# A change to a kernel

A Trainium2 kernel in Tile for eight cores. Each change is traced through the code before it is run; then its result is given, and at the end why.

## The inputs

From the reference program:

~~~python
D_MODEL = 1024
BATCH = 1
SEQ = 1024
DEPTH = 1
GLA_HEADS = 4
GLA_V = D_MODEL // 2
GLA_DV = GLA_V // GLA_HEADS
GLA_DK = GLA_DV // 2
GLA_QK = GLA_HEADS * GLA_DK
GLA_GATE_RANK = 16
GLA_GATE_NORMALIZER = 16.0
HGRN_HEADS = 4
HGRN_V = D_MODEL - GLA_V
HGRN_DV = HGRN_V // HGRN_HEADS
HGRN_DK = 128
HGRN_K = HGRN_HEADS * HGRN_DK
MIX_WIDTH = GLA_V + HGRN_V
CHUNK = 64
D_FF = 4 * D_MODEL
N_MOD = 6
EPS = 1e-6
IN_SPLITS = (GLA_QK, GLA_QK, GLA_V, GLA_GATE_RANK, GLA_V,
             HGRN_K, HGRN_K, HGRN_V, HGRN_V)
IN_WIDTH = sum(IN_SPLITS)
IN_OFFSETS = [int(o) for o in np.cumsum(IN_SPLITS)[:-1]]
kernel_name = "hymba_style_gla_hgrn2_adaln_layer"
_drawn_inputs = setup_float32
def setup_float32(seed: int = 0) -> dict:
    key = jax.random.key(0)
    ks = jax.random.split(key, 14)
    nrm = jax.random.normal
    f32 = jnp.float32
    return {
        "x": nrm(ks[0], (BATCH, SEQ, D_MODEL), f32),
        "c": nrm(ks[1], (BATCH, D_MODEL), f32),
        "w_ada": nrm(ks[2], (DEPTH, D_MODEL, N_MOD * D_MODEL), f32) * (D_MODEL ** -0.5),
        "b_ada": nrm(ks[3], (DEPTH, N_MOD * D_MODEL), f32) * 0.02,
        "w_in": nrm(ks[4], (DEPTH, D_MODEL, IN_WIDTH), f32) * (D_MODEL ** -0.5),
        "gla_gate_w2": nrm(ks[5], (DEPTH, GLA_GATE_RANK, GLA_QK), f32) * (GLA_GATE_RANK ** -0.5),
        "gla_gate_b2": nrm(ks[6], (DEPTH, GLA_QK), f32) * 0.02,
        "gla_norm_g": 1.0 + 0.02 * nrm(ks[7], (DEPTH, GLA_DV), f32),
        "hgrn_lb_logits": nrm(ks[8], (DEPTH + 1, HGRN_K), f32) * 0.1,
        "hgrn_norm_g": 1.0 + 0.02 * nrm(ks[9], (DEPTH, HGRN_DV), f32),
        "w_out": nrm(ks[10], (DEPTH, MIX_WIDTH, D_MODEL), f32) * (MIX_WIDTH ** -0.5),
        "w_mlp1": nrm(ks[11], (DEPTH, D_MODEL, D_FF), f32) * (D_MODEL ** -0.5),
        "w_mlp2": nrm(ks[12], (DEPTH, D_FF, D_MODEL), f32) * (D_FF ** -0.5),
        "final_norm_g": 1.0 + 0.02 * nrm(ks[13], (D_MODEL,), f32),
    }
def setup_float32(seed=0):
    import zlib
    import numpy as np
    out = dict(_drawn_inputs(seed))
    spreads = {}
    factors = {'gla_gate_b2': 8.0,
     'gla_norm_g': 8.0,
     'hgrn_lb_logits': 8.0,
     'hgrn_norm_g': 8.0,
     'final_norm_g': 2.838}
    for name, (base, spread) in spreads.items():
        noise = np.random.default_rng([zlib.crc32(name.encode()), seed]).standard_normal(out[name].shape)
        drawn = base * np.exp(spread * noise) if base else spread * noise
        out[name] = __import__('jax').numpy.asarray(drawn.astype(out[name].dtype))
    for name, factor in factors.items():
        out[name] = (out[name] * factor).astype(out[name].dtype)
    return out
def setup_inputs():
    return {k: jnp.asarray(v).astype(jnp.bfloat16) for k, v in setup_float32(0).items()}
~~~

## The kernel

This version passes the check below. Parts that the changes do not touch are left out, as marked.

~~~python
import ml_dtypes
import numpy as np
import concourse.bass as bass
import concourse.tile as tile
from concourse import mybir
from concourse.expressions import smax, smin
from concourse.libnrt import get_dma_mask_from_physical, logical_to_physical_core_id
from concourse.replica_groups import PhysicalAddress
from contextlib import ExitStack
F32 = mybir.dt.float32
BF16 = mybir.dt.bfloat16
ACT = mybir.ActivationFunctionType
ALU = mybir.AluOpType
AX = mybir.AxisListType
ENG = mybir.EngineType
ALL = ("core_a", "core_b", "hbm")
GROUPS = [list(range(8))]
EPS = 1e-6
def input_shard_spec():
    return {
        "c": (None, ALL),
        "w_ada": (None, ALL, None),
    }
def _core_table():
    tab = np.zeros((8, 128, 8), np.float32)
    for r in range(8):
        h = float(r >= 4)
        g = 1.0 - h
        tab[r, :, 0] = h
        tab[r, :, 1] = g
        tab[r, :, 3] = -h
        tab[r, :, 4] = np.log(1.0 if h else 0.25)
        tab[r, :, 6] = 1.0 if h else 1.0 / 16.0
        tab[r, :, 7] = -tab[r, :, 6]
    return tab
def kernel(tc, ins, outs):
# ... lines 37 to 52 left out
    odd = pid % 2
    def at(v, hi):
        return nc.s_assert_within(v, 0, hi)
    with ExitStack() as st:
        per = st.enter_context(tc.tile_pool(name="per", bufs=1))
        psA = st.enter_context(tc.tile_pool(name="psA", bufs=1, space=bass.MemoryType.PSUM))
        early = per
        def bank(nm, tag, dt=F32):
            return psA.tile([128, 512 if dt == F32 else 1024], dt, name=nm, tag=tag)
        def ptile(sh, dt, nm, **kw):
            return per.tile(list(sh), dt, name=nm, **kw)
# ... lines 64 to 67 left out
        prx = [ptile([128, 8, 64], F32, f"prx{h}") for h in range(2)]
        xT = [[ptile([128, 8, 4, 64], BF16, f"xT{h}{b}") for b in range(2)] for h in range(2)]
        every = [ptile([128, 8, (512, 256, 256)[q]], BF16, f"every{q}") for q in range(3)]
        ones = ptile([128, 128], BF16, "ones")
# ... lines 72 to 75 left out
        ms.enter_context(tc.manual_schedule(engines={ENG.PE, ENG.Activation, ENG.DVE, ENG.SP, ENG.Pool}))
        xo = ptile([128, 1024], BF16, "xo")
        nc.sync.dma_start(out=xo[0:64, :], in_=x[0, bass.ds(at(pid * 64, 448), 64), :])
        nc.gpsimd.dma_start(out=xo[64:128, :], in_=x[0, bass.ds(at(pid * 64 + 512, 960), 64), :])
        cst = ptile([128, 192], BF16, "cst")
        nc.sync.dma_start(out=cst[:], in_=cst_d[:, :])
        ident, mask = cst[:, 0:128], cst[:, 128:192]
        c_t = ptile([128, 1], BF16, "c_t")
        nc.sync.dma_start(out=c_t[:], in_=c[0, :].rearrange("(p o) -> p o", o=1))
# ... lines 85 to 88 left out
        tab = ptile([128, 8], F32, "tab")
        nc.gpsimd.dma_start(out=tab[:], in_=core_tab[bass.ds(pid, 1), :, :].rearrange("o p f -> (o p) f"))
        w2t = ptile([128, 128], BF16, "w2t")
        lrT = ptile([128, 8, 128], BF16, "lrT")
        b2t = ptile([1, 128], BF16, "b2t")
        nc.gpsimd.memset(w2t[:], 0.0)
        nc.gpsimd.memset(b2t[:], 0.0)
        nc.gpsimd.memset(lrT[:], 0.0)
        nc.gpsimd.dma_start(out=w2t[0:16, 0:64], in_=w2g[0, :, bass.ds(at(hd * 64, 192), 64)])
        nc.gpsimd.dma_start(out=b2t[:, 0:64], in_=b2g[:, bass.ds(at(hd * 64, 192), 64)])
        bada_t = ptile([48, 128], BF16, "bada_t")
        nc.gpsimd.dma_start(out=bada_t[:], in_=b_ada[0, :].rearrange("(j p) -> j p", p=128))
        cx = ExitStack()
        cc = cx.enter_context(tc.collective(
            replica_groups=GROUPS, shared_outs=[mg0[:], mg1[:], mT[0][:], mT[1][:], *(t[:] for p in xT for t in p),
                                               *(t[:, 1] for t in h2x), *(t[:] for t in prx), *(e[:] for e in every)], sems=15))
        big = []
        def after(i, j, why):
            tc.add_manual_dep(
                i.ins, j.ins.name,
                mybir.DependencyInfo(mybir.DependencyClass.Sync, mybir.DependencyReason.DATA), reason=why)
        def load(dst, src, depth=3):
            i = nc.sync.dma_start(out=dst, in_=src)
            big.append(i)
            if len(big) > depth:
                after(i, big[-1 - depth], "limit the loads in flight")
            return i
        def wcols(off, n):
            return w_in[0, :, bass.ds(at(off, 3600 - n), n)].rearrange("(k p) f -> p k f", p=128)
        wz = ptile([128, 8, 128], BF16, "wz")
        wq = ptile([128, 8, 128], BF16, "wq")
        wv = ptile([128, 8, 128], BF16, "wv")
        wg = ptile([128, 8, 128], BF16, "wg")
        nc.sync.dma_start(out=wz[:], in_=wcols(pid * 128 + 1552, 128))
        lbl = ptile([128, 2], BF16, "lbl")
        ng = ptile([128, 2], BF16, "ng")
        for i in range(2):
            nc.sync.dma_start(
                out=lbl[:, i:i + 1],
                in_=ins["hgrn_lb_logits"][i, bass.ds(at(hd * 128, 384), 128)].rearrange("(p o) -> p o", o=1))
        nc.sync.dma_start(out=ng[:, 0:1], in_=ins["gla_norm_g"][0, :].rearrange("(p o) -> p o", o=1))
        nc.sync.dma_start(out=ng[:, 1:2], in_=ins["hgrn_norm_g"][0, :].rearrange("(p o) -> p o", o=1))
        flagH, flagG = tab[:, 0:1], tab[:, 1:2]
        epsc = ptile([128, 1], F32, "epsc")
        nc.vector.memset(epsc[:], EPS)
        nc.scalar.preload_act_table_set("natural_log_exp_and_others")
        xs = ptile([128, 2], F32, "xs")
        sj = ptile([128, 1024], BF16, "sj")
        ct = ptile([128, 1], F32, "ct")
        nc.scalar.activation(sj[:, 0:512], xo[:, 0:512], ACT.Square, accum_out=xs[:, 0:1])
        nc.vector.scalar_tensor_tensor(sj[:, 512:], xo[:, 512:], 1.0, xo[:, 512:], ALU.mult, ALU.mult, accum_out=xs[:, 1:2])
        xr = ptile([128, 1], F32, "xr")
        nc.vector.tensor_tensor(xr[:], xs[:, 0:1], xs[:, 1:2], ALU.add)
        nc.scalar.activation(ct[:], c_t[:], ACT.Exp, scale=-1.0)
        nc.scalar.activation(xr[:], xr[:], ACT.Ln, scale=1.0 / 1024, bias=epsc[:])
        nc.scalar.activation(xr[:], xr[:], ACT.Exp, scale=-0.5)
        nc.vector.tensor_scalar(ct[:], ct[:], 1.0, None, op0=ALU.add)
        nc.vector.reciprocal(ct[:], ct[:])
        cs = ptile([128, 1], BF16, "cs")
        nc.vector.tensor_tensor(cs[:], c_t[:], ct[:], ALU.mult)
        xn = ptile([128, 1024], BF16, "xn")
        nc.vector.tensor_scalar(xn[:], xo[:], xr[:], None, op0=ALU.mult)
        def dummies(n):
            wm = bank(f"wm{len(warmed)}", "p2")
            warmed.append(n)
            for i in range(n):
                nc.tensor.matmul(wm[:, 0:128], ones[:], ones[:], start=True, stop=True)
        warmed = []
        dummies(50)
        pst = bank("pst", "p0", BF16)
        ptv = pst[:].rearrange("p (k c) -> p k c", k=8)
        for k in range(8):
            nc.tensor.transpose(ptv[:, k, :], xn[:, k * 128:(k + 1) * 128], ident)
        xnT = [ptile([128, 8, 64], BF16, f"xnT{h}") for h in range(2)]
        nc.vector.tensor_copy(xnT[0][:], ptv[:, :, 0:64])
        psm = bank("psm", "p4")
        for j in range(16):
            nc.tensor.matmul(psm[:, j:j + 1], wa0[:, j * 128:(j + 1) * 128], cs[:], start=True, stop=True)
        pslr = bank("pslr", "p3", BF16)
        plv = pslr[:].rearrange("p (k c) -> p k c", k=8)
        for k in range(8):
            nc.tensor.transpose(plv[0:16, k, :], wlr[:, k, :], ident)
        nc.scalar.copy(lrT[0:16, 0:4], plv[0:16, 0:4])
        nc.scalar.copy(lrT[0:16, 4:8], plv[0:16, 4:8])
        mp0 = ptile([128, 16], F32, "mp0")
        mp_i = nc.vector.tensor_copy(mp0[:], psm[:, 0:16])
        nc.vector.tensor_scalar(w2t[:], w2t[:], flagG, None, op0=ALU.mult)
        inc = cc.remote_dma_broadcast_einops(mg0[:], mp0[:], remote_sem=cc.sems[0], repeat="R p f -> S p R f")
        cc.wait_inc(cc.sems[0], inc, acquire=[mg0[:]])
        def x_send(h):
            for b in range(2):
                inc = cc.remote_dma_broadcast_einops(
                    xT[h][b][:].rearrange("p r k c -> p r (k c)"), xnT[h][:, b * 4:b * 4 + 4, :].rearrange("p k c -> p (k c)"),
                    remote_sem=cc.sems[4 + 2 * h + b], repeat="R p f -> S p R f")
                cc.wait_inc(cc.sems[4 + 2 * h + b], inc, acquire=[xT[h][b][:]])
        x_send(0)
        psb = bank("psb", "p5", BF16)
        nc.tensor.transpose(psb[:, 0:48], bada_t[:], ident[0:48, 0:48])
        bad = ptile([128, 48], F32, "bad")
        nc.vector.tensor_copy(bad[:], psb[:, 0:48])
        identH = ptile([128, 128], BF16, "identH")
        nc.vector.tensor_scalar(identH[:], ident, flagH, None, op0=ALU.mult)
        dummies(3)
        wze = ptile([128, 8, 128], BF16, "wze")
        for hh in range(2):
            psz = bank(f"psz{hh}", f"p{6 + hh}")
            dummies(2 * hh)
            pzv = psz[:].rearrange("p (k c) -> p k c", k=4)
            for k in range(4):
                nc.tensor.matmul(pzv[:, k, :], lrT[:, hh * 4 + k, :], w2t[:], start=(k == 0), stop=False)
            nc.tensor.matmul(psz[:], identH[:], wz[:, hh * 4:hh * 4 + 4, :].rearrange("p k c -> p (k c)"), start=False, stop=True)
            nc.scalar.copy(wze[:, hh * 4:hh * 4 + 4, :], pzv)
        mod0 = ptile([128, 16], F32, "mod0")
        nc.vector.tensor_reduce(mod0[:], mg0[:].rearrange("p r j -> p j r"), axis=AX.X, op=ALU.add)
        nc.vector.tensor_tensor(mod0[:], mod0[:], bad[:, 0:16], ALU.add)
        m_i = nc.vector.tensor_scalar(mod0[:, 8:16], mod0[:, 8:16], 1.0, None, op0=ALU.add)
        xoT = ptile([128, 8, 128], BF16, "xoT")
        pso = bank("pso", "p1", BF16)
        pov = pso[:].rearrange("p (k c) -> p k c", k=8)
        for k in range(8):
            nc.tensor.transpose(pov[:, k, :], xo[:, k * 128:(k + 1) * 128], ident)
        dummies(2)
        nc.vector.tensor_scalar(b2t[:], b2t[:], tab[0:1, 1:2], None, op0=ALU.mult)
        ones1 = ptile([1, 512], BF16, "ones1")
        nc.vector.memset(ones1[:], 1.0)
        scz = []
        for h in range(2):
            z = ptile([128, 4, 128], BF16, f"scz{h}")
            nc.vector.memset(z[:], 0.0)
            scz.append(z)
        def wqcols(off):
            return wcols(pid * 64 + mx * 64 + off, 64)
        i_ld = load(wq[:, :, 0:64], wqcols(g * 1296), depth=9)
        after(i_ld, mp_i, "behind the gather")
        load(wq[:, :, 64:128], wqcols(g * 1104 + 256), depth=9)
        load(wv[:], wcols(pid * 128 + g * 1552 + 512, 128), depth=9)
        i_wg = load(wg[:], wcols(pid * 128 + g * 1536 + 1040, 128), depth=9)
        grow = ptile([128, 512], BF16, "grow")
        for b in range(2):
            nc.sync.dma_start(
                out=grow[b * 64:(b + 1) * 64, :],
                in_=ins["final_norm_g"][b * 512:(b + 1) * 512].rearrange("(o f) -> o f", o=1).to_broadcast([64, 512]))
        wa1 = []
        for i in range(2):
            t = ptile([128, 2048], BF16, f"wa1_{i}")
            load(t[:], w_ada[0, :, 2048 + i * 2048:4096 + i * 2048])
            wa1.append(t)
        wo = [ptile([128, 4, 1024], BF16, f"wo{i}", tag=f"wo{i}") for i in range(2)]
        for i in range(4):
            load(wo[i // 2][:, (i % 2) * 2:(i % 2) * 2 + 2, :], w_out[0, i * 256:(i + 1) * 256, :].rearrange("(k p) f -> p k f", p=128))
        xm = [[ptile([128, 4, 512], BF16, f"xm{h}{b}") for b in range(2)] for h in range(2)]
        def x_mod(h, b, on_pool=(), which=range(4)):
            for i in which:
                k = b * 4 + i
                d = xm[h][b][:, i, :].rearrange("p (r c) -> p r c", r=8)
                if i == 3:
                    nc.scalar.activation(d, xT[h][b][:, :, i, :], ACT.Identity, scale=mod0[:, 8 + k:9 + k], bias=mod0[:, k:k + 1])
                else:
                    eng = nc.gpsimd if i in on_pool else nc.vector
                    eng.tensor_scalar(d, xT[h][b][:, :, i, :], mod0[:, 8 + k:9 + k], mod0[:, k:k + 1], op0=ALU.mult, op1=ALU.add)
        k4 = ptile([128, 8], F32, "k4")
        lb, ck, ab, nck, gain = (k4[:, i:i + 1] for i in range(5))
        def consts():
            lf32 = ptile([128, 2], F32, "lf32")
            nc.vector.tensor_copy(lf32[:], lbl[:])
            lm = ptile([128, 1], F32, "lm")
            nc.vector.tensor_tensor(lm[:], lf32[:, 0:1], lf32[:, 1:2], ALU.max)
            nc.vector.tensor_scalar(lf32[:], lf32[:], lm[:], None, op0=ALU.subtract)
            nc.scalar.activation(lf32[:], lf32[:], ACT.Exp)
            gf = ptile([128, 2], F32, "gf")
            nc.vector.tensor_copy(gf[:], ng[:])
            nc.vector.tensor_tensor(gf[:, 0:1], gf[:, 0:1], flagG, ALU.mult)
            nc.vector.scalar_tensor_tensor(gain, gf[:, 1:2], flagH, gf[:, 0:1], ALU.mult, ALU.add)
            ls = ptile([128, 1], F32, "ls")
            nc.vector.tensor_tensor(ls[:], lf32[:, 0:1], lf32[:, 1:2], ALU.add)
            nc.vector.reciprocal(ls[:], ls[:])
            nc.vector.scalar_tensor_tensor(lb, lf32[:, 0:1], ls[:], flagH, ALU.mult, ALU.mult)
            nc.vector.scalar_tensor_tensor(ck, lf32[:, 1:2], ls[:], flagH, ALU.mult, ALU.mult)
            nc.vector.tensor_tensor(ab, lb, flagG, ALU.add)
            nc.vector.tensor_scalar(nck, ck, -1.0, None, op0=ALU.mult)
        zp, qp, gp, vp = [None] * 2, [None] * 2, [None] * 2, [None] * 2
        def proj(w, h, nm, tag, bias=None, at=None):
            ps = bank(f"ps_{nm}{h}", tag)
            for k in range(8):
                nc.tensor.matmul(ps[:], w[:, k, :], xm[h][k // 4][:, k % 4, :], start=(k == 0), stop=(k == 7 and bias is None))
                if at is not None and k in at:
                    at[k]()
            if bias is not None:
                nc.tensor.matmul(ps[:], bias[:], ones1[:], start=False, stop=True)
            return ps
        def proj_v(h, rows, tag):
            if rows[0] == 0:
                vp[h] = bank(f"vp{h}", tag)
            for r in rows:
                for k in range(8):
                    nc.tensor.matmul(vp[h][:, r * 128:(r + 1) * 128], xm[h][k // 4][:, k % 4, r * 128:(r + 1) * 128], wv[:, k, :], start=(k == 0), stop=(k == 7))
        def sb(nm, h, dt=BF16, sh=(128, 512)):
            return ptile(sh, dt, f"{nm}{h}")
        SG, W, WG, LF, CUM, EP, EM, RHO, QR, KR, KT, V, U = ([None, None] for _ in range(13))
        mids = ptile([128, 17], F32, "mids")
        def z_a(h):
            SG[h] = sb("sg", h, F32)
            W[h] = sb("w", h, F32)
            nc.scalar.activation(SG[h][:], zp[h][:], ACT.Abs)
            def exp():
                nc.scalar.activation(SG[h][:], SG[h][:], ACT.Exp, scale=-1.0)
            def ln():
                nc.scalar.activation(SG[h][:], SG[h][:], ACT.Ln, bias=1.0)
            return exp, ln
        def z_w(h):
            nc.vector.scalar_tensor_tensor(W[h][:], zp[h][:], 0.0, SG[h][:], ALU.min, ALU.subtract)
        def z_b(h):
            LF[h] = sb("lf", h, F32)
            nc.scalar.activation(SG[h][:], W[h][:], ACT.Exp)
            nc.scalar.activation(LF[h][:], SG[h][:], ACT.Ln, scale=ck, bias=ab)
        def z_wg(h):
            WG[h] = sb("wgt", h, F32)
            nc.vector.tensor_scalar(WG[h][:], W[h][:], flagG, None, op0=ALU.mult)
        def z_scan(h):
            CUM[h] = sb("cum", h, F32)
            init = 0.0 if h == 0 else CUM[0][:, 511:512]
            nc.vector.tensor_tensor_scan(CUM[h][:], LF[h][:], WG[h][:], init, ALU.add, ALU.add)
            cv = CUM[h][:].rearrange("p (n c) -> p n c", c=64)
            mid = cv[:, :, 31:32]
            nc.gpsimd.tensor_copy(mids[:, 1 + h * 8:9 + h * 8].unsqueeze(2), mid)
            RHO[h] = sb("rho", h, F32, (128, 8))
            lo = 1 - h
            nc.gpsimd.tensor_tensor(RHO[h][:, lo:8], mids[:, 1 + h * 8 + lo:9 + h * 8], mids[:, h * 8 + lo:8 + h * 8], ALU.subtract)
        def z_sub(h, lo=0, n=512):
            cv = CUM[h][:, lo:lo + n].rearrange("p (n c) -> p n c", c=64)
            nc.vector.tensor_tensor(
                LF[h][:, lo:lo + n].rearrange("p (n c) -> p n c", c=64), cv, cv[:, :, 31:32].to_broadcast([128, n // 64, 64]), ALU.subtract)
        def z_em(h, lo=0, n=512):
            if lo == 0:
                EM[h] = sb("em", h)
            nc.scalar.activation(EM[h][:, lo:lo + n], LF[h][:, lo:lo + n], ACT.Exp, scale=tab[:, 7:8])
        def z_rho(h):
            lo = 1 - h
            nc.scalar.activation(RHO[h][:, lo:8], RHO[h][:, lo:8], ACT.Exp, scale=tab[:, 6:7])
        def z_ep(h, lo=0, n=512):
            if lo == 0:
                EP[h] = sb("ep", h)
            nc.scalar.activation(EP[h][:, lo:lo + n], LF[h][:, lo:lo + n], ACT.Exp, scale=tab[:, 6:7], bias=tab[:, 4:5])
        def k_ts(h):
            KR[h] = sb("kr", h)
            nc.gpsimd.tensor_scalar(KR[h][:], SG[h][:], nck, ck, op0=ALU.mult, op1=ALU.add)
        def k_a(h, eng):
            eng.scalar_tensor_tensor(KR[h][0:64, :], qp[h][64:128, :], tab[0:64, 1:2], KR[h][0:64, :], ALU.mult, ALU.add)
        def sigm(dst, src, scale):
            t = ptile([128, 512], F32, f"sgm_{dst.tensor.name}", tag="sgm", bufs=2)
            nc.scalar.activation(t[:], src, ACT.Exp, scale=scale)
            def rest():
                nc.scalar.activation(t[:], t[:], ACT.Ln, bias=1.0)
                nc.scalar.activation(dst, t[:], ACT.Exp, scale=-1.0)
            return rest
        def q_act(h):
            QR[h] = sb("qr", h)
            return sigm(QR[h][:], qp[h][:], tab[:, 3:4])
        def q_pre(h):
            nc.vector.tensor_tensor(QR[h][:], QR[h][:], qp[h][:], ALU.mult)
        def k_fin(h, lo=0, n=512):
            nc.vector.tensor_tensor(KR[h][:, lo:lo + n], KR[h][:, lo:lo + n], EM[h][:, lo:lo + n], ALU.mult)
        def q_fin(h):
            nc.vector.tensor_tensor(QR[h][:], QR[h][:], EP[h][:], ALU.mult)
        def v_evac(h, eng):
            V[h] = sb("v", h, BF16, (128, 4, 128))
            eng(V[h][:], vp[h][:].rearrange("p (r c) -> p r c", c=128))
        def g_act(h):
            U[h] = sb("u", h)
            sigm(U[h][:], gp[h][:], -1.0)()
        def g_mul(h):
            nc.vector.tensor_tensor(U[h][:], U[h][:], gp[h][:], ALU.mult)
        ktv = [None, None]
        def kt_pe(h):
            ktp = bank(f"ktp{h}", ("p2", "p6")[h], BF16)
            ktv[h] = ktp[:, 0:512].rearrange("p (r c) -> p r c", c=128)
            for r in range(4):
                nc.tensor.transpose(ktv[h][:, r, :], KR[h][:, r * 128:(r + 1) * 128], ident)
        def kt_ev(h, eng):
            KT[h] = sb("kt", h, BF16, (128, 4, 128))
            eng(KT[h][:], ktv[h])
        scv = [None, None]
        def sc_pe(h):
            scp = bank(f"scp{h}", f"p{6 + h}")
            scv[h] = scp[:, 0:256].rearrange("p (r c) -> p r c", c=64)
            for n in range(8):
                lo = (n % 2) * 64
                nc.tensor.matmul(scv[h][lo:lo + 64, n // 2, :], KR[h][:, n * 64:n * 64 + 64], QR[h][:, n * 64:n * 64 + 64], start=True, stop=True)
        def sc_ev(h):
            for lo in (0, 64):
                nc.vector.tensor_tensor(scz[h][lo:lo + 64, :, lo:lo + 64], scv[h][lo:lo + 64], mask[lo:lo + 64].unsqueeze(1).to_broadcast([64, 4, 64]), ALU.mult)
        up = [None, None]
        def u_pe(h):
            up[h] = []
            for par in range(2):
                lo = par * 64
                ub = bank(f"up{h}{par}", (("p4", "p0"), ("p5", "p0"))[h][par])
                uv = ub[:].rearrange("p (r c) -> p r c", c=128)
                for i in range(4):
                    nc.tensor.matmul(uv[:, i, :], KT[h][lo:lo + 64, i, :], V[h][lo:lo + 64, i, :], start=True, stop=True)
                up[h].append(uv)
        op = [None, None]
        Q = [None]
        TT = [[None] * 8, [None] * 8]
        def chain(h, fill):
            for n in range(8):
                u = up[h][n % 2][:, n // 2, :]
                Qn = ptile([128, 128], F32, f"Q{h}{n}", tag="Q", bufs=6)
                if h == 0 and n == 0:
                    nc.vector.tensor_copy(Qn[:], u)
                else:
                    T = ptile([128, 128], BF16, f"T{h}{n}", tag="T", bufs=8)
                    last = h == 1 and n == 7
                    def step():
                        nc.vector.scalar_tensor_tensor(Qn[:], Q[0], RHO[h][:, n:n + 1], u, ALU.mult, ALU.add)
# ... lines 404 to 416 left out
        def intra(h):
            op[h] = bank(f"op{h}", ("p2", "p4")[h])
            for i in range(4):
                nc.tensor.matmul(op[h][:, i * 128:i * 128 + 128], V[h][:, i, :], scz[h][:, i, :], start=(i == 0), stop=False)
        def inter(h):
            for n in range(8):
                if TT[h][n] is not None:
                    nc.tensor.matmul(op[h][:, n * 64:n * 64 + 64], TT[h][n][:], QR[h][:, n * 64:n * 64 + 64], start=False, stop=(n == 7))
        SQ = [None, None]
        def norm_a(h):
            SQ[h] = sb("sq", h)
            for q in (slice(0, 256), slice(256, 512)):
                nc.scalar.activation(SQ[h][:, q], op[h][:, q], ACT.Square)
        def norm_u(h):
            nc.vector.scalar_tensor_tensor(U[h][:], op[h][:], gain, U[h][:], ALU.mult, ALU.mult)
        ssp = [None, None]
        mix = [None, None]
        def norm_pe(h):
            ssp[h] = [bank(f"ssp{h}{q}", ("p0", ("p6", "p7")[h])[q]) for q in range(2)]
            for q in range(2):
                nc.tensor.matmul(ssp[h][q][:, 0:256], ones[:], SQ[h][:, q * 256:(q + 1) * 256], start=True, stop=True)
        def norm_ln(h):
            for q in range(2):
                nc.scalar.activation(W[h][:, q * 256:(q + 1) * 256], ssp[h][q][:, 0:256], ACT.Ln, scale=1.0 / 128, bias=epsc[:])
            for q in (slice(0, 256), slice(256, 512)):
                nc.scalar.activation(SQ[h][:, q], W[h][:, q], ACT.Exp, scale=-0.5)
        def norm_b(h):
            for q in (slice(0, 256), slice(256, 512)):
                mix[h] = nc.vector.tensor_tensor(U[h][:, q], U[h][:, q], SQ[h][:, q], ALU.mult)
            inc = cc.remote_dma_broadcast_einops(
                mT[h][:], U[h][:].rearrange("p (s f) -> p s f", s=8), remote_sem=cc.sems[2 + h], rearrange="R p S f -> S p R f")
            cc.wait_inc(cc.sems[2 + h], inc, acquire=[mT[h][:]])
        mod1 = ptile([128, 32], F32, "mod1")
        def mod_part():
            psm1 = bank("psm1", "p1")
            for j in range(32):
                nc.tensor.matmul(psm1[:, j:j + 1], wa1[j // 16][:, (j % 16) * 128:(j % 16 + 1) * 128], cs[:], start=True, stop=True)
            return psm1
        def mod_send(mp1):
            inc = cc.remote_dma_broadcast_einops(mg1[:], mp1[:], remote_sem=cc.sems[1], repeat="R p f -> S p R f")
            cc.wait_inc(cc.sems[1], inc, acquire=[mg1[:]])
        def mod_a():
            nc.vector.tensor_reduce(mod1[:], mg1[:].rearrange("p r j -> p j r"), axis=AX.X, op=ALU.add)
        def mod_b():
            nc.vector.tensor_tensor(mod1[:], mod1[:], bad[:, 16:48], ALU.add)
            nc.vector.tensor_scalar(mod1[:, 16:24], mod1[:, 16:24], 1.0, None, op0=ALU.add)
# ... lines 463 to 465 left out
        def out_pe(h, b):
            m0, n = groups[h][b]
            yp = bank(f"yp{h}{b}", (("p2", "p0", "p4", "p6"), ("p3", "p4"))[h][b])
            yv = yp[:, 0:64 * n].rearrange("p (m c) -> p m c", c=64)
            for i in range(n):
                for k in range(8):
                    lo = (m0 + i) * 128
                    nc.tensor.matmul(yv[:, i, :], wo[k // 4][:, k % 4, lo:lo + 128], mT[h][:, k, :], start=(k == 0), stop=(k == 7))
            ypv[h].append(yv)
        def out_x(h, b):
            rs = slice(h * 64, h * 64 + 64)
            m0, n = groups[h][b]
            if b == 0:
                s2[h] = ptile([128, 8, 64], BF16, f"s2{h}")
            for i in range(n):
                m = m0 + i
                nc.vector.scalar_tensor_tensor(x1T[:, m, rs], ypv[h][b][:, i, :], mod1[:, m:m + 1], xoT[:, m, rs], ALU.mult, ALU.add)
            nc.scalar.activation(s2[h][:, m0:m0 + n, :], x1T[:, m0:m0 + n, rs], ACT.Square)
        def out_ss(h, lo=0, n=8):
            if lo == 0:
                ssq[h] = bank(f"ssq{h}", "p0")
            for m in range(lo, lo + n):
                nc.tensor.matmul(ssq[h][:, 0:64], ones[:], s2[h][:, m, :], start=(m == 0), stop=(m == 7))
        r2 = [None, None]
        def out_ln(h):
            r2[h] = ptile([128, 64], F32, f"r2{h}")
            nc.scalar.activation(r2[h][:], ssq[h][:, 0:64], ACT.Ln, scale=1.0 / 1024, bias=epsc[:])
            nc.scalar.activation(r2[h][:], r2[h][:], ACT.Exp, scale=-0.5)
        x1s = [None, None]
        def out_pre(h):
            x1s[h] = ptile([128, 8, 64], F32, f"x1s{h}", tag="wq")
            for lo in (0, 4):
                nc.vector.tensor_tensor(
                    x1s[h][:, lo:lo + 4], x1T[:, lo:lo + 4, h * 64:h * 64 + 64],
                    mod1[:, 16 + lo:20 + lo].unsqueeze(2).to_broadcast([128, 4, 64]), ALU.mult)
        def out_norm(h):
            hn = ptile([128, 8, 64], F32, f"hn{h}", tag=("wv", "wg")[h])
            for lo in (0, 4):
                nc.vector.tensor_tensor(hn[:, lo:lo + 4], x1s[h][:, lo:lo + 4], r2[h][:].unsqueeze(1).to_broadcast([128, 4, 64]), ALU.mult)
                nc.vector.tensor_tensor(
                    h2x[h][:, 0, lo:lo + 4], hn[:, lo:lo + 4], mod1[:, 8 + lo:12 + lo].unsqueeze(2).to_broadcast([128, 4, 64]), ALU.add)
        def pair_send(dst, src, sem):
            for arm in tc.SwitchCoreId([ENG.Pool]):
                peer = logical_to_physical_core_id(arm.logical ^ 1, arm.node_id_4)
                m = get_dma_mask_from_physical(arm.pa.phys, peer)
                assert m == 0xFFFF
                pa = PhysicalAddress.from_phys(peer, node_id=arm.node_id_4)
                cc.remote_dma(dst, src, remote_sem=cc.sems[sem], pid=pa.pnc, routing_id=pa.rid, dma_engine_mask=m)
        def pair_wait(dst, sem):
            cc.wait_inc(cc.sems[sem], 16, acquire=[dst])
        uh = []
        nb = [0]
        def mlp1(h, js, sides, mid={}, sq=True):
            pu = bank(f"pu{nb[0]}", ("p2", "p1", "p6", "p2", "p1", "p2", "p1", "p6", "p3")[nb[0]])
            n = 64 * len(sides)
            w = len(js) * n
            pv = pu[:, 0:w].rearrange("p (j c) -> p j c", c=n)
            lo = sides[0] * 64
            for lo8 in (0, 4):
                for jj, j in enumerate(js):
                    for k in range(lo8, lo8 + 4):
                        nc.tensor.matmul(pv[:, jj, :], w1[j // 2][:, k, (j % 2) * 128:(j % 2 + 1) * 128],
                                         h2x[h][:, sides[0]:sides[-1] + 1, k, :], start=(jj == 0 and k == 0), stop=(jj == len(js) - 1 and k == 7))
                    if lo8 == 4 and jj in mid:
                        mid[jj]()
            ur = ptile([128, 512], BF16, f"ur{nb[0]}", tag=f"kt{nb[0] % 2}")
            nb[0] += 1
            uv = ur[:, 0:w].rearrange("p (j c) -> p j c", c=n)
            def square():
                nc.scalar.activation(ur[:, 0:w], pu[:, 0:w], ACT.Relu)
                if h == 0:
                    nc.scalar.activation(uh[h][:, js[0]:js[-1] + 1, lo:lo + n], uv, ACT.Square)
                else:
                    nc.vector.tensor_tensor(uh[h][:, js[0]:js[-1] + 1, lo:lo + n], uv, uv, ALU.mult)
            if sq:
                square()
            return square
        def mlp2(dst, h, j, m, lo, n, start, stop):
            nc.tensor.matmul(dst, w2[m // 4 * 4 + j // 4][:, j % 4, (m % 4) * 128:(m % 4 + 1) * 128], uh[h][:, j, lo:lo + n], start=start, stop=stop)
        pw = []
        xp = []
        def gated(h, b, src, eng):
            for i in range(4):
                m = b * 4 + i
                if eng is nc.scalar:
                    nc.scalar.activation(pw[h][:, m, :], src[:, i, :], ACT.Copy, scale=mod1[:, 24 + m:25 + m])
                else:
                    nc.vector.tensor_scalar(pw[h][:, m, :], src[:, i, :], mod1[:, 24 + m:25 + m], None, op0=ALU.mult)
        x2T = []
# ... lines 555 to 557 left out
        def fin_x(h):
            nc.vector.tensor_tensor(xp[h][:], x1T[:, :, h * 64:h * 64 + 64], prx[h][:], ALU.add)
        def fin_ev(h, m, src):
            nc.vector.scalar_tensor_tensor(x2T[h][:, m, :], src, mod1[:, 24 + m:25 + m], xp[h][:, m, :], ALU.mult, ALU.add)
        def fin_sq(h, lo, n):
            nc.scalar.activation(sq2[h][:, lo:lo + n, :], x2T[h][:, lo:lo + n, :], ACT.Square)
        def fin_pe(h, m):
            for o in (0, 64):
                nc.tensor.matmul(ssf[h][o:o + 64, 0:1], sq2[h][:, m, :], ones[:, 0:1], start=(m == 0), stop=(m == 7))
            o = (m // 4) * 64
            nc.tensor.transpose(pf[h][o:o + 64, (m % 4) * 128:(m % 4 + 1) * 128], x2T[h][:, m, :], ident)
        fin = [ptile([128, (512, 256, 256)[q]], BF16, f"fin{q}", tag=("kr0", "kr1", "ep0")[q]) for q in range(3)]
        rf = [ptile([128, 1], F32, f"rf{h}") for h in range(2)]
        def fin_r(h):
            nc.scalar.activation(rf[h][:], ssf[h][:, 0:1], ACT.Ln, scale=1.0 / 1024, bias=epsc[:])
            nc.scalar.activation(rf[h][:], rf[h][:], ACT.Exp, scale=-0.5)
        def fin_out(h, q, c0, n):
            nc.vector.scalar_tensor_tensor(fin[q][:], pf[h][:, c0:c0 + n], rf[h][:], grow[:, c0:c0 + n], ALU.mult, ALU.mult)
        def gather(dst, src, sem):
            for arm in tc.SwitchCoreId([ENG.Pool]):
                rank = arm.logical % 8
# ... lines 579 to 581 left out
                if rank == 0:
                    nc.gpsimd.tensor_copy(dst[:, 0, :], src)
                    inbound = 0
                    for o in range(1, 8):
                        m = get_dma_mask_from_physical(logical_to_physical_core_id(base + o, node), root)
                        inbound += bin(m).count("1")
                    cc.wait_inc(cc.sems[sem], inbound, acquire=[dst])
                else:
                    pa = PhysicalAddress.from_phys(root, node_id=node)
                    cc.remote_dma(
                        dst[:, rank, :], src, remote_sem=cc.sems[sem], pid=pa.pnc, routing_id=pa.rid,
                        dma_engine_mask=get_dma_mask_from_physical(arm.pa.phys, root))
        def write(h, src, c0, n):
            with tc.If(sp_pid == 0):
                for b in range(2):
                    lo = b * 512 + c0
                    nc.sync.dma_start(
                        out=out[0, h * 512:(h + 1) * 512, lo:lo + n].rearrange("(r j) f -> j r f", j=64),
                        in_=src[b * 64:(b + 1) * 64, :, :])
        dve, act = nc.vector.tensor_copy, nc.scalar.copy
        x_mod(0, 0)
        x_mod(0, 1, on_pool=(2,))
        ev_i = nc.scalar.copy(xnT[1][:], ptv[:, :, 64:128])
        after(i_wg, ev_i, "behind the gather")
        x_send(1)
        nc.gpsimd.memset(every[1][:, 4:8], 0.0)
        nc.gpsimd.memset(every[2][:, 0:2], 0.0)
        zp[0] = proj(wze, 0, "z", "p4", b2t)
        qp[0] = proj(wq, 0, "q", "p6")
        consts()
        nc.vector.tensor_copy(xoT[:], pov)
        for f in z_a(0):
            f()
        kx = [ptile([64, 512], BF16, f"kx{h}") for h in range(2)]
        def k_x(h):
            nc.scalar.activation(kx[h][:], qp[h][64:128, :], ACT.Copy, scale=tab[0:64, 1:2])
        def k_add(h):
            nc.gpsimd.tensor_tensor(KR[h][0:64, :], KR[h][0:64, :], kx[h][:], ALU.add)
        k_x(0)
        z_w(0)
        z_wg(0)
        z_b(0)
        k_ts(0)
        k_add(0)
        x_mod(1, 0)
        proj_v(0, (0, 1, 2, 3), "p0")
        v_evac(0, act)
        z_scan(0)
        for lo in (0, 256):
            z_sub(0, lo, 256)
        x_mod(1, 1, which=(0,))
        for lo in (0, 256):
            z_em(0, lo, 256)
            k_fin(0, lo, 256)
        z_rho(0)
        q_act(0)()
        z_ep(0)
        x_mod(1, 1, on_pool=(1, 2), which=(1, 2))
        def x13():
            nc.vector.tensor_scalar(
                xm[1][1][:, 3, :].rearrange("p (r c) -> p r c", r=8), xT[1][1][:, :, 3, :], mod0[:, 15:16], mod0[:, 7:8], op0=ALU.mult, op1=ALU.add)
        def kt0():
            kt_pe(0)
            kt_ev(0, dve)
            x13()
        def g0():
            gp[0] = proj(wg, 0, "g", "p3", at={4: kt0, 6: lambda: u_pe(0)})
        zp[1] = proj(wze, 1, "z", "p5", b2t, at={3: g0})
        g_act(0)
        za1 = []
        def qf():
            q_fin(0)
            sc_pe(0)
        psm1 = mod_part()
        mp1 = ptile([128, 32], F32, "mp1")
        chain(0, {1: lambda: q_pre(0), 3: qf, 5: lambda: (nc.scalar.copy(mp1[:], psm1[:, 0:32]), mod_send(mp1)), 6: lambda: sc_ev(0)})
        za1[:] = z_a(1)
        za1[0]()
        def mix0():
            intra(0)
            inter(0)
            norm_a(0)
            za1[1]()
            g_mul(0)
        qp[1] = proj(wq, 1, "q", "p7", at={3: mix0})
        norm_u(0)
        norm_pe(0)
# ... lines 669 to 673 left out
        mod_b()
        nc.gpsimd.memset(every[2][:, 2:8], 0.0)
        w1 = []
        for i in range(8):
            t = ptile([128, 8, 256], BF16, f"w1_{i}")
            i_ld = load(t[:], w_m1[0, :, bass.ds(at(odd * 2048 + i * 256, 3840), 256)].rearrange("(k p) f -> p k f", p=128))
            if i == 1:
                after(i_ld, mix[0], "let the exchange pass")
            w1.append(t)
        w2 = []
        for i in range(8):
            t = ptile([128, 4, 512], BF16, f"w2_{i}", tag=("xT00", "xT01", "xT10", "xT11", "wa1_0", "wa1_1", "xm10", "xm11")[i])
            load(t[:], w_m2[0, bass.ds(at(odd * 2048 + (i % 4) * 512, 3584), 512), (i // 4) * 512:(i // 4 + 1) * 512].rearrange(
                "(k p) f -> p k f", p=128))
            w2.append(t)
        z_b(1)
        k_ts(1)
        proj_v(1, (0, 1, 2, 3), "p1")
        z_scan(1)
        k_x(1)
        k_add(1)
        q_act(1)()
        def out0():
            for b in range(4):
                out_pe(0, b)
            for b in range(4):
                out_x(0, b)
        gp[1] = proj(wg, 1, "g", "p3", at={3: out0, 5: lambda: out_ss(0, 0, 6)})
        out_ss(0, 6, 2)
        out_pre(0)
        z_sub(1)
        v_evac(1, act)
        dummies(12)
        out_ln(0)
        z_em(1)
# ... lines 709 to 713 left out
        def kt1():
            kt_pe(1)
            kt_ev(1, dve)
            q_pre(1)
            q_fin(1)
        uh[:] = [ptile([128, 16, 128], BF16, f"uh{h}", tag=f"xm0{h}") for h in range(2)]
        mlp1(0, range(0, 8), (0,), mid={1: kt1, 7: lambda: u_pe(1)})
        g_act(1)
        mlp1(0, range(8, 12), (0,), mid={0: lambda: sc_pe(1)})
        chain(1, {2: lambda: sc_ev(1)})
        pair_wait(h2x[0][:, 1], 8)
        def inter1():
            intra(1)
            inter(1)
            norm_a(1)
            g_mul(1)
            norm_u(1)
        def ss1():
            norm_pe(1)
            norm_ln(1)
            norm_b(1)
# ... lines 735 to 738 left out
        def ya_pe(b, mid=None):
            y = bank(f"ya{b}", ("p5", "p7")[b])
            yv = y[:].rearrange("p (m c) -> p m c", c=128)
            for j0 in (0, 4, 8, 12):
                for i in range(4):
                    for j in range(j0, j0 + 4):
                        mlp2(yv[:, i, :], 0, j, b * 4 + i, 0, 128, i == 0 and j == 0, i == 3 and j == 15)
                if j0 == 4 and mid is not None:
                    mid()
            gated(0, b, yv[:, :, 64:128], nc.scalar)
            ya.append(yv)
# ... lines 750 to 752 left out
        def out1():
            for b in range(2):
                out_pe(1, b)
                out_x(1, b)
        def ss2():
            out_ss(1)
            out_pre(1)
            out_ln(1)
            out_norm(1)
            pair_send(h2x[1][:, 1], h2x[1][:, 0], 9)
# ... lines 763 to 821 left out
~~~

## The check

Each version is built for the chip and then run in the instruction-level simulator with its race detector on. The run must end, and the outputs must be finite and agree with the reference within bounds. A version can fail by a data race, a semaphore race, a deadlock, NaN or inf, wrong values, a read of memory that it has not written, or a refusal by the build. The simulator fills memory that was never written with NaN and refuses most reads of bytes that still belong to an earlier tile. Tile gives a tile its slot at its first write; tiles of one tag take their slots in the order in which the code first writes them, while other ready work may be reordered; a deadlock over slots is found when the kernel is built. The race detector takes semaphore waits and drains, with what follows from them, as order. Queue order serves between TensorE's matmuls and transposes, except in the row-tile case below; on another engine it does not order a compute instruction's write after an earlier compute instruction's read, whatever the distance. It also counts as data races, when nothing orders them, two engines on one PSUM bank and 32-partition quadrant, reads included; two matmuls from different row tiles of one tiling mode into one bank and quadrant; and two Pool instructions in which different Q7 cores both read or both write the same 16 partitions, the cores being counted from each operand's start partition. A wait on an engine's compute instruction covers its earlier compute instructions. Most reads of SBUF or PSUM bytes last written under another tensor's name are refused, padding included.

## Change 1, to the kernel above

~~~diff
--- before.py
+++ after.py
@@ -147,31 +147,39 @@
         cs = ptile([128, 1], BF16, "cs")
         nc.vector.tensor_tensor(cs[:], c_t[:], ct[:], ALU.mult)
         xn = ptile([128, 1024], BF16, "xn")
-        nc.vector.tensor_scalar(xn[:], xo[:], xr[:], None, op0=ALU.mult)
+        for lo in (0, 512):
+            nc.vector.tensor_scalar(xn[:, lo:lo + 512], xo[:, lo:lo + 512], xr[:], None, op0=ALU.mult)
         def dummies(n):
             wm = bank(f"wm{len(warmed)}", "p2")
             warmed.append(n)
             for i in range(n):
                 nc.tensor.matmul(wm[:, 0:128], ones[:], ones[:], start=True, stop=True)
         warmed = []
-        dummies(50)
-        pst = bank("pst", "p0", BF16)
-        ptv = pst[:].rearrange("p (k c) -> p k c", k=8)
-        for k in range(8):
-            nc.tensor.transpose(ptv[:, k, :], xn[:, k * 128:(k + 1) * 128], ident)
-        xnT = [ptile([128, 8, 64], BF16, f"xnT{h}") for h in range(2)]
-        nc.vector.tensor_copy(xnT[0][:], ptv[:, :, 0:64])
+        dummies(54)
         psm = bank("psm", "p4")
         for j in range(16):
             nc.tensor.matmul(psm[:, j:j + 1], wa0[:, j * 128:(j + 1) * 128], cs[:], start=True, stop=True)
+        mp0 = ptile([128, 16], F32, "mp0")
+        mp_i = nc.vector.tensor_copy(mp0[:], psm[:, 0:16])
+        pst = [bank("pst0", "p0", BF16), bank("pst1", "p2", BF16)]
+        ptv = [p[:, 0:512].rearrange("p (k c) -> p k c", k=4) for p in pst]
+        xnT = [ptile([128, 8, 64], BF16, f"xnT{h}") for h in range(2)]
+        for b in range(2):
+            for k in range(4):
+                lo = (b * 4 + k) * 128
+                nc.tensor.transpose(ptv[b][:, k, :], xn[:, lo:lo + 128], ident)
+            nc.vector.tensor_copy(xnT[0][:, b * 4:b * 4 + 4], ptv[b][:, :, 0:64])
         pslr = bank("pslr", "p3", BF16)
         plv = pslr[:].rearrange("p (k c) -> p k c", k=8)
         for k in range(8):
             nc.tensor.transpose(plv[0:16, k, :], wlr[:, k, :], ident)
         nc.scalar.copy(lrT[0:16, 0:4], plv[0:16, 0:4])
         nc.scalar.copy(lrT[0:16, 4:8], plv[0:16, 4:8])
-        mp0 = ptile([128, 16], F32, "mp0")
-        mp_i = nc.vector.tensor_copy(mp0[:], psm[:, 0:16])
+        xoT = ptile([128, 8, 128], BF16, "xoT")
+        pso = bank("pso", "p1", BF16)
+        pov = pso[:].rearrange("p (k c) -> p k c", k=8)
+        for k in range(8):
+            nc.tensor.transpose(pov[:, k, :], xo[:, k * 128:(k + 1) * 128], ident)
         nc.vector.tensor_scalar(w2t[:], w2t[:], flagG, None, op0=ALU.mult)
         inc = cc.remote_dma_broadcast_einops(mg0[:], mp0[:], remote_sem=cc.sems[0], repeat="R p f -> S p R f")
         cc.wait_inc(cc.sems[0], inc, acquire=[mg0[:]])
@@ -182,13 +190,19 @@
                     remote_sem=cc.sems[4 + 2 * h + b], repeat="R p f -> S p R f")
                 cc.wait_inc(cc.sems[4 + 2 * h + b], inc, acquire=[xT[h][b][:]])
         x_send(0)
+        ones1 = ptile([1, 512], BF16, "ones1")
+        nc.gpsimd.memset(ones1[:], 1.0)
+        scz = []
+        for h in range(2):
+            z = ptile([128, 4, 128], BF16, f"scz{h}")
+            nc.gpsimd.memset(z[:], 0.0)
+            scz.append(z)
         psb = bank("psb", "p5", BF16)
         nc.tensor.transpose(psb[:, 0:48], bada_t[:], ident[0:48, 0:48])
         bad = ptile([128, 48], F32, "bad")
         nc.vector.tensor_copy(bad[:], psb[:, 0:48])
         identH = ptile([128, 128], BF16, "identH")
         nc.vector.tensor_scalar(identH[:], ident, flagH, None, op0=ALU.mult)
-        dummies(3)
         wze = ptile([128, 8, 128], BF16, "wze")
         for hh in range(2):
             psz = bank(f"psz{hh}", f"p{6 + hh}")
@@ -202,20 +216,8 @@
         nc.vector.tensor_reduce(mod0[:], mg0[:].rearrange("p r j -> p j r"), axis=AX.X, op=ALU.add)
         nc.vector.tensor_tensor(mod0[:], mod0[:], bad[:, 0:16], ALU.add)
         m_i = nc.vector.tensor_scalar(mod0[:, 8:16], mod0[:, 8:16], 1.0, None, op0=ALU.add)
-        xoT = ptile([128, 8, 128], BF16, "xoT")
-        pso = bank("pso", "p1", BF16)
-        pov = pso[:].rearrange("p (k c) -> p k c", k=8)
-        for k in range(8):
-            nc.tensor.transpose(pov[:, k, :], xo[:, k * 128:(k + 1) * 128], ident)
-        dummies(2)
+        nc.vector.tensor_copy(xoT[:], pov)
         nc.vector.tensor_scalar(b2t[:], b2t[:], tab[0:1, 1:2], None, op0=ALU.mult)
-        ones1 = ptile([1, 512], BF16, "ones1")
-        nc.vector.memset(ones1[:], 1.0)
-        scz = []
-        for h in range(2):
-            z = ptile([128, 4, 128], BF16, f"scz{h}")
-            nc.vector.memset(z[:], 0.0)
-            scz.append(z)
         def wqcols(off):
             return wcols(pid * 64 + mx * 64 + off, 64)
         i_ld = load(wq[:, :, 0:64], wqcols(g * 1296), depth=9)
@@ -248,20 +250,21 @@
                     eng.tensor_scalar(d, xT[h][b][:, :, i, :], mod0[:, 8 + k:9 + k], mod0[:, k:k + 1], op0=ALU.mult, op1=ALU.add)
         k4 = ptile([128, 8], F32, "k4")
         lb, ck, ab, nck, gain = (k4[:, i:i + 1] for i in range(5))
-        def consts():
-            lf32 = ptile([128, 2], F32, "lf32")
+        lf32 = ptile([128, 2], F32, "lf32")
+        def consts_a():
             nc.vector.tensor_copy(lf32[:], lbl[:])
             lm = ptile([128, 1], F32, "lm")
             nc.vector.tensor_tensor(lm[:], lf32[:, 0:1], lf32[:, 1:2], ALU.max)
             nc.vector.tensor_scalar(lf32[:], lf32[:], lm[:], None, op0=ALU.subtract)
             nc.scalar.activation(lf32[:], lf32[:], ACT.Exp)
+        def consts_b():
             gf = ptile([128, 2], F32, "gf")
             nc.vector.tensor_copy(gf[:], ng[:])
-            nc.vector.tensor_tensor(gf[:, 0:1], gf[:, 0:1], flagG, ALU.mult)
-            nc.vector.scalar_tensor_tensor(gain, gf[:, 1:2], flagH, gf[:, 0:1], ALU.mult, ALU.add)
             ls = ptile([128, 1], F32, "ls")
             nc.vector.tensor_tensor(ls[:], lf32[:, 0:1], lf32[:, 1:2], ALU.add)
+            nc.vector.tensor_tensor(gf[:, 0:1], gf[:, 0:1], flagG, ALU.mult)
             nc.vector.reciprocal(ls[:], ls[:])
+            nc.vector.scalar_tensor_tensor(gain, gf[:, 1:2], flagH, gf[:, 0:1], ALU.mult, ALU.add)
             nc.vector.scalar_tensor_tensor(lb, lf32[:, 0:1], ls[:], flagH, ALU.mult, ALU.mult)
             nc.vector.scalar_tensor_tensor(ck, lf32[:, 1:2], ls[:], flagH, ALU.mult, ALU.mult)
             nc.vector.tensor_tensor(ab, lb, flagG, ALU.add)
@@ -269,12 +272,12 @@
         zp, qp, gp, vp = [None] * 2, [None] * 2, [None] * 2, [None] * 2
         def proj(w, h, nm, tag, bias=None, at=None):
             ps = bank(f"ps_{nm}{h}", tag)
+            if bias is not None:
+                nc.tensor.matmul(ps[:], bias[:], ones1[:], start=True, stop=False)
             for k in range(8):
-                nc.tensor.matmul(ps[:], w[:, k, :], xm[h][k // 4][:, k % 4, :], start=(k == 0), stop=(k == 7 and bias is None))
+                nc.tensor.matmul(ps[:], w[:, k, :], xm[h][k // 4][:, k % 4, :], start=(k == 0 and bias is None), stop=(k == 7))
                 if at is not None and k in at:
                     at[k]()
-            if bias is not None:
-                nc.tensor.matmul(ps[:], bias[:], ones1[:], start=False, stop=True)
             return ps
         def proj_v(h, rows, tag):
             if rows[0] == 0:
@@ -286,28 +289,42 @@
             return ptile(sh, dt, f"{nm}{h}")
         SG, W, WG, LF, CUM, EP, EM, RHO, QR, KR, KT, V, U = ([None, None] for _ in range(13))
         mids = ptile([128, 17], F32, "mids")
+        H2 = (slice(0, 256), slice(256, 512))
         def z_a(h):
             SG[h] = sb("sg", h, F32)
             W[h] = sb("w", h, F32)
-            nc.scalar.activation(SG[h][:], zp[h][:], ACT.Abs)
+            if h == 0:
+                for q in H2:
+                    nc.vector.tensor_scalar(SG[h][:, q], zp[h][:, q], 0.0, None, op0=ALU.abs_max)
+            else:
+                nc.scalar.activation(SG[h][:], zp[h][:], ACT.Abs)
+            qs = H2 if h == 0 else (slice(0, 512),)
             def exp():
-                nc.scalar.activation(SG[h][:], SG[h][:], ACT.Exp, scale=-1.0)
+                for q in qs:
+                    nc.scalar.activation(SG[h][:, q], SG[h][:, q], ACT.Exp, scale=-1.0)
             def ln():
-                nc.scalar.activation(SG[h][:], SG[h][:], ACT.Ln, bias=1.0)
+                for q in qs:
+                    nc.scalar.activation(SG[h][:, q], SG[h][:, q], ACT.Ln, bias=1.0)
             return exp, ln
         def z_w(h):
-            nc.vector.scalar_tensor_tensor(W[h][:], zp[h][:], 0.0, SG[h][:], ALU.min, ALU.subtract)
+            for q in H2 if h == 0 else (slice(0, 512),):
+                nc.vector.scalar_tensor_tensor(W[h][:, q], zp[h][:, q], 0.0, SG[h][:, q], ALU.min, ALU.subtract)
         def z_b(h):
             LF[h] = sb("lf", h, F32)
-            nc.scalar.activation(SG[h][:], W[h][:], ACT.Exp)
-            nc.scalar.activation(LF[h][:], SG[h][:], ACT.Ln, scale=ck, bias=ab)
+            qs = H2 if h == 0 else (slice(0, 512),)
+            for q in qs:
+                nc.scalar.activation(SG[h][:, q], W[h][:, q], ACT.Exp)
+            for q in qs:
+                nc.scalar.activation(LF[h][:, q], SG[h][:, q], ACT.Ln, scale=ck, bias=ab)
         def z_wg(h):
             WG[h] = sb("wgt", h, F32)
             nc.vector.tensor_scalar(WG[h][:], W[h][:], flagG, None, op0=ALU.mult)
         def z_scan(h):
             CUM[h] = sb("cum", h, F32)
             init = 0.0 if h == 0 else CUM[0][:, 511:512]
-            nc.vector.tensor_tensor_scan(CUM[h][:], LF[h][:], WG[h][:], init, ALU.add, ALU.add)
+            for q in H2 if h == 0 else (slice(0, 512),):
+                nc.vector.tensor_tensor_scan(CUM[h][:, q], LF[h][:, q], WG[h][:, q], init, ALU.add, ALU.add)
+                init = CUM[h][:, 255:256]
             cv = CUM[h][:].rearrange("p (n c) -> p n c", c=64)
             mid = cv[:, :, 31:32]
             nc.gpsimd.tensor_copy(mids[:, 1 + h * 8:9 + h * 8].unsqueeze(2), mid)
@@ -600,17 +617,18 @@
                         in_=src[b * 64:(b + 1) * 64, :, :])
         dve, act = nc.vector.tensor_copy, nc.scalar.copy
         x_mod(0, 0)
+        consts_a()
         x_mod(0, 1, on_pool=(2,))
-        ev_i = nc.scalar.copy(xnT[1][:], ptv[:, :, 64:128])
-        after(i_wg, ev_i, "behind the gather")
+        for b in range(2):
+            nc.scalar.copy(xnT[1][:, b * 4:b * 4 + 4], ptv[b][:, :, 64:128])
         x_send(1)
         nc.gpsimd.memset(every[1][:, 4:8], 0.0)
         nc.gpsimd.memset(every[2][:, 0:2], 0.0)
         zp[0] = proj(wze, 0, "z", "p4", b2t)
         qp[0] = proj(wq, 0, "q", "p6")
-        consts()
-        nc.vector.tensor_copy(xoT[:], pov)
-        for f in z_a(0):
+        za0 = z_a(0)
+        consts_b()
+        for f in za0:
             f()
         kx = [ptile([64, 512], BF16, f"kx{h}") for h in range(2)]
         def k_x(h):
@@ -623,12 +641,13 @@
         z_b(0)
         k_ts(0)
         k_add(0)
-        x_mod(1, 0)
         proj_v(0, (0, 1, 2, 3), "p0")
-        v_evac(0, act)
+        gp[0] = proj(wg, 0, "g", "p3")
         z_scan(0)
         for lo in (0, 256):
             z_sub(0, lo, 256)
+        x_mod(1, 0, on_pool=(2,))
+        v_evac(0, act)
         x_mod(1, 1, which=(0,))
         for lo in (0, 256):
             z_em(0, lo, 256)
@@ -637,16 +656,12 @@
         q_act(0)()
         z_ep(0)
         x_mod(1, 1, on_pool=(1, 2), which=(1, 2))
-        def x13():
-            nc.vector.tensor_scalar(
-                xm[1][1][:, 3, :].rearrange("p (r c) -> p r c", r=8), xT[1][1][:, :, 3, :], mod0[:, 15:16], mod0[:, 7:8], op0=ALU.mult, op1=ALU.add)
         def kt0():
             kt_pe(0)
             kt_ev(0, dve)
-            x13()
-        def g0():
-            gp[0] = proj(wg, 0, "g", "p3", at={4: kt0, 6: lambda: u_pe(0)})
-        zp[1] = proj(wze, 1, "z", "p5", b2t, at={3: g0})
+            nc.vector.tensor_scalar(
+                xm[1][1][:, 3, :].rearrange("p (r c) -> p r c", r=8), xT[1][1][:, :, 3, :], mod0[:, 15:16], mod0[:, 7:8], op0=ALU.mult, op1=ALU.add)
+        zp[1] = proj(wze, 1, "z", "p5", b2t, at={1: kt0, 3: lambda: u_pe(0)})
         g_act(0)
         za1 = []
         def qf():
~~~

### Trace

1. The hunks, in order.
- Hunk 1: `xn` is scaled in two halves. `dummies(50)` becomes `dummies(54)` (tag p2). `psm` (p4) and `mp0` move ahead. `pst` becomes two banks, `pst0` on p0 and `pst1` on p2. `xnT[0]` is evacuated in two copies. The `xoT` transposes into p1 move up.
- Hunk 2: `ones1` and `scz` are set by Pool, earlier. `dummies(3)` goes.
- Hunk 3: `xoT` is copied from `pov` here. `dummies(2)` goes, and the old `ones1`/`scz` memsets go.
- Hunk 4: `consts` is split into `consts_a` and `consts_b`.
- Hunk 5: the bias matmul of `proj` comes first.
- Hunk 6: for h = 0, `z_a`, `z_w`, `z_b` and `z_scan` work in halves; Abs moves to DVE.
- Hunk 7: `xnT[1]` is evacuated by two ACT copies. The dependency `after(i_wg, ev_i)` goes.
- Hunk 8: `gp[0]` is projected before `z_scan(0)`; `x_mod(1, 0)` and `v_evac(0)` move.
- Hunk 9: `zp[1]` takes `at={1: kt0, 3: u_pe(0)}` and `g0` goes.

2. First half of hunk 1. `xn` columns 0:512 and 512:1024 are both written before any transpose; transpose b=0,k=3 reads 384:512 and b=1,k=3 reads 896:1024. Coverage is complete. `psm` reads `cs`, written by DVE above it, and `mp0` reads columns 0:16, all written by the 16 matmuls. `wa0` lies in the left-out setup and was used the same way before. Nothing wrong there.

3. The new bank geometry. `bank(..., BF16)` gives 1024 elements, 2048 bytes. `p[:, 0:512]` with k=4 gives 4 x 128 bf16 per bank, so each transpose writes an even, aligned run of 128. `ptv[b][:, :, 0:64]` is [128,4,64], the shape of `xnT[0][:, b*4:b*4+4]`. The shapes hold.

4. Who holds p2, and for how long? psA has `bufs=1`, so tag p2 is a single slot. First trip: `dummies(54)` writes `wm0`. Next, `pst1` is first written by PE at b=1, k=0. It needs `wm0` released; its only accessors are the earlier PE matmuls, so that handover works. The readers of `pst1` are `nc.vector.tensor_copy(xnT[0][:, 4:8], ptv[1][:, :, 0:64])` at once, and, much later, `nc.scalar.copy(xnT[1][:, b * 4:b * 4 + 4], ptv[b][:, :, 64:128])` with b=1. That second read stands after `x_mod(0, 1, on_pool=(2,))`. So `pst1` keeps p2 until that ACT copy.

5. Does anything write p2 in between? `dummies(3)` and `dummies(2)` were removed, which looks like exactly this precaution. But between hunks 2 and 3 lie unchanged lines: the loop `for hh in range(2)` with `psz = bank(...)`, then `dummies(2 * hh)`. Old line 194 is the `psz` line and the next hunk starts at 202, so 195, the `dummies(2 * hh)` line, is not altered. Trip hh=0: `dummies(0)` makes tile `wm1` and writes nothing, hence takes no slot. Trip hh=1: `dummies(2)` makes `wm2` with tag p2 and issues two matmuls into it. This first write needs p2, still held by `pst1`.

6. Can p2 be freed before that write? The last accessor of `pst1` is the ACT copy of `xnT[1][:, 4:8]`. All five engines are under `tc.manual_schedule(engines={PE, Activation, DVE, SP, Pool})`, so each issues in code order. ACT's order is: `lrT` copies, `wze` copy hh=0, `wze` copy hh=1, `x_mod(0,0)` i=3, the Exp of `consts_a`, `x_mod(0,1)` i=3, `xnT[1]` b=0, then `xnT[1]` b=1.
PE's order at hh=1 is: `dummies(2)`, four matmuls into `psz1`, the `identH` matmul with stop=True.
- PE `wm2` waits for release of `pst1`, that is for ACT's `xnT[1]` b=1 copy.
- That ACT copy stands behind `nc.scalar.copy(wze[:, 4:8, :], pzv)`.
- That copy reads `psz1`, whose matmuls stand behind the `wm2` matmuls on PE.
The cycle is closed.

7. Is there an escape in the old arrangement that still applies? Before, `pst` was on p0 and held until `ev_i`; the next p0 tile was `vp0`, later in the code than `ev_i`. Every `dummies` call used p2, which carried only `wm` tiles until `ktp0`. The change put a long-lived tile on p2. The two tiles are different names on one tag, so nothing merges them; `wm2` cannot be placed in another bank, its tag having one buffer. `pst` also remains referenced by `ptv`, and a release depends on all accessors in any case.

8. Remaining places, briefly. p0: `pst0` is read by both copies before `vp0` is first written; good. p1: `pov` is now copied by DVE before anything else takes p1. p3: `pslr` is read by two ACT copies, then `ps_g0` follows; `g_act(0)` and `g_mul(0)` read it before the later `yp10`/`ps_g1` use.

9. `proj` with bias: the K=1 matmul writes all 512 columns with start=True, so bits are cleared and set across the bank, and the eight others accumulate; the Trainium skill's page on PSUM states a `first_mm` matmul overwrites and later ones add. The sum is the same. `ones1` on Pool and `b2t` on DVE are written earlier in the code.

10. Half-wise scan: for h=0, the second half starts from `CUM[0][:, 255:256]`, just written by the first half; Tile tracks that dependency. For h=1, `init` is reset after its only trip, unused. `abs_max` with 0.0 on DVE reads one PSUM input, permitted. `lf32` is written in `consts_a` before `consts_b` reads it.

11. `xm[1][1]` slice 3 is written inside `kt0` at k=1, before the k=7 matmul that reads it. `ktp0` on p2 comes after all of the above. `u_pe(0)` at k=3 needs p4 (readers of `zp[0]` already issued) and p0 (`v_evac(0)` issued earlier on ACT). No second cycle shows. The dropped dependency of `i_wg` only paced a load; `wg`'s reads are still tracked.

12. Weighing: the cycle of step 6 involves only printed lines and holds on every run, ahead of any data question. Slot deadlocks are found at the build, so nothing in the simulator or its race detector can be met first. Forecast: the build should report a deadlock over the p2 slot, between `wm2` and `pst1`.

Verdict before the run: it deadlocks (chance of passing: 4 in 100).

### Result

The version deadlocked.

~~~text
concourse.bass_interp.DeadlockException: Deadlock detected!
Tile wm2_447 (needed by I-448, InstMatmult from kernel.py::156) is waiting for a slot of tag 'p2' of pool 'psA' (bufs=1); all of that tag's slots are held by pst1_384.
If the tiles on a line above must be live at the same time, raise bufs= for their tag or give some of them another tag.
Core 0, ins I-449, InstMatmult from kernel.py::156 deadlocked waiting for instruction I-448, InstMatmult from kernel.py::156 to start in instruction I-449
Core 0, ins I-450, InstMatmult from kernel.py::212 deadlocked waiting for instruction I-449, InstMatmult from kernel.py::156 to start in instruction I-450
Core 0, ins I-451, InstMatmult from kernel.py::212 deadlocked waiting for instruction I-450, InstMatmult from kernel.py::212 to start in instruction I-451
Core 0, ins I-452, InstMatmult from kernel.py::212 deadlocked waiting for instruction I-450, InstMatmult from kernel.py::212 to start in instruction I-452
Core 0, ins I-454, InstMatmult from kernel.py::213 deadlocked waiting for instruction I-453, InstMatmult from kernel.py::212 to start in instruction I-454
Core 0, ins I-454, InstMatmult from kernel.py::213 deadlocked waiting for instruction I-451, InstMatmult from kernels/tile_own_a
~~~

## Trying a fix

Steps 5 and 6 found it: `wm2_447`, at I-448, wants the one p2 slot that `pst1_384` holds. The last line of the message is cut. A repair can remove that p2 write; `dummies(2 * hh)` computes nothing, and its neighbours `dummies(3)` and `dummies(2)` were already dropped.

~~~diff
--- before.py
+++ after.py
@@ -207,5 +207,4 @@
         for hh in range(2):
             psz = bank(f"psz{hh}", f"p{6 + hh}")
-            dummies(2 * hh)
             pzv = psz[:].rearrange("p (k c) -> p k c", k=4)
             for k in range(4):
~~~

Without the line, `psz1` needs only p7 and PE reaches it while `pst1` lives. ACT then evacuates `wze` and reads `pst1`, so p2 is free before `ktp0`, the next printed p2 writer. No result used `wm2`, and no space or count changes. The remaining risk is a second fault that the deadlock hid, in the moved projections, the halved scan or the left-out lines; none shows in the printed code. Chance of passing: 88 in 100.

The patched version stopped with an error in the simulator.

~~~text
concourse.bass_interp.WorkerFailure: Worker process crashed during simulation: 2 (exit code 1), 3 (exit code 1), 4 (exit code 1), 5 (exit code 1), 6 (exit code 1), 7 (exit code 1), 8 (exit code 1)
Worker 2 raised NotImplementedError: DVE TensorScalarPtr wait:S[PE_88]>=114 out=[dt.float32@sg0_529_set:[[512, 128], [1, 256]]] in=[dt.float32@ps_z0_510_set:[[512, 128], [1, 256]], 0] op0=AluOpType.abs_max reverse0=False op1=AluOpType.bypass reverse1=False apply_transpose=False is_tensor_scalar_addr=False is_scalar_tensor_tensor=False is_tensor_tensor_scan=False negate_second_output=False  update:S[DVE_88]++1 layer=timed_kernel: abs_max has no VectorE implementation on trn2 (neuron-cc rejects it); use GpSimd
(The other workers' errors are in this exception's `raised`, and on stderr.)
~~~

### A second try, on top of the first

The build no longer reports the p2 deadlock, so the first fault is gone and another, which it hid, now shows. Worker 2, the only one whose error is printed, refuses a DVE instruction on `sg0_529` and `ps_z0_510` with `op0=AluOpType.abs_max`: that operation has no VectorE implementation on trn2. This is the line of change 1 in `z_a`, for h = 0; step 10 checked its PSUM input and took the operation as permitted. GpSimd, which the message offers, cannot read `zp[h]`, since the Trainium skill's page on PSUM bars it from PSUM. A repair can form the same absolute value with operations DVE has. The negated z in `SG`, then its maximum with z, does so; each instruction takes one PSUM input, and Abs stays off ACT as the change intended. No other printed line uses `abs_max`.

~~~diff
--- before.py
+++ after.py
@@ -295,5 +295,6 @@
             if h == 0:
                 for q in H2:
-                    nc.vector.tensor_scalar(SG[h][:, q], zp[h][:, q], 0.0, None, op0=ALU.abs_max)
+                    nc.vector.tensor_scalar(SG[h][:, q], zp[h][:, q], -1.0, None, op0=ALU.mult)
+                    nc.vector.tensor_tensor(SG[h][:, q], SG[h][:, q], zp[h][:, q], ALU.max)
             else:
                 nc.scalar.activation(SG[h][:], zp[h][:], ACT.Abs)
~~~

Negation is exact in fp32, so max(-z, z) equals |z|. `tensor_scalar` with mult and `tensor_tensor` with max already stand elsewhere on DVE, and `q_pre` uses the same form with one in-place and one PSUM operand. Tile orders the second instruction after the first and the Exp after both. No tile or bank is added. The risk left is a later fault that the halted run never reached, in the split scan or the moved `gp[0]`; the trace found none. Chance of passing: 89 in 100.

The patched version passed the check.

The patched version passed; it was not run on a chip. Both patches cure their faults: no write asks for p2 while `pst1` is live, and the absolute value uses operations that VectorE has. Given up are the two warm-up matmuls before `psz1`, and each half costs one more VectorE instruction. The split scan and the moved `gp[0]` passed only together with the rest. No other printed place needs mending.

## Why change 1 failed

With `bufs=1`, a tile's first write waits for the last accessor of the tag's previous tile, and under `tc.manual_schedule` each engine issues in code order. Such a wait deadlocks when that accessor depends on work queued behind the write. Before the change `pst` lay on `p0`, and every `p2` tile up to this point was a `wm` tile that TensorE alone used, so `dummies(2 * hh)` was safe.

The second fault follows another rule: an operation needs an implementation on the engine that issues it, and a legal operand is not enough. The simulator's message says that VectorE has none for `abs_max` on trn2. The original kernel took this absolute value on ScalarE with `ACT.Abs`.

On a chip. The build stops while the instructions are being ordered, so no program exists and nothing reaches a chip.

The trace in hindsight. The forecast of the deadlock was right, and steps 4 to 6 decided it: one slot for `p2`, the unchanged `dummies(2 * hh)` between two hunks, and the ACT order.

The trace missed the second fault. Step 10 weighed only where the operand of `abs_max` lies, one PSUM input, and called it permitted; it did not ask whether VectorE has the operation. The deadlock stopped the build first, so this fault showed only in the next run.

The patched version keeps the half-wise scan and the bias-first `proj`, and its pass bears out what steps 9 and 10 say of them. Step 2 leans on the left-out setup for `wa0`; the pass raised no objection there.

To carry over. When a PSUM tile moves to a tag with `bufs=1` and its last read is far down another engine's queue, list every tile of that tag first written between the moved tile's first write and that read, unchanged lines between hunks included. Then check that the read does not itself wait on work queued behind such a write. When an operation moves to another engine, check that this engine implements it, as well as where its operands lie.
